# A change to a kernel

A Trainium2 kernel in raw Bass. Each change is traced through the code before it is run; then its result is given, and at the end why.

## The inputs

From the reference program:

~~~python
D_MODEL = 1024
BATCH = 1
SEQ = 256
DEPTH = 1
DEC_BATCH = 1
DEC_SEQ = 64
PAST_LEN = 512
CHUNK = 64
Q_BLOCK = 128
FOX_HD = 64
FOX_HEADS = (D_MODEL // 2) // FOX_HD
FOX_W = FOX_HEADS * FOX_HD
DIFF_HD = 64
DIFF_HEADS = (D_MODEL // 2) // (2 * DIFF_HD)
DIFF_W = DIFF_HEADS * 2 * DIFF_HD
MIX_WIDTH = FOX_W + DIFF_W
OFF_FQ = 0
OFF_FK = OFF_FQ + FOX_W
OFF_FV = OFF_FK + FOX_W
OFF_FF = OFF_FV + FOX_W
OFF_DQ = OFF_FF + FOX_HEADS
OFF_DK = OFF_DQ + DIFF_W
OFF_DV = OFF_DK + DIFF_W
IN_COLS = OFF_DV + DIFF_W
NUM_BUCKETS = 32
MAX_DISTANCE = 128
N_EXPERTS = 32
TOP_K = 4
D_FF = D_MODEL
SWIGLU_LIMIT = 7.0
SWIGLU_ALPHA = 1.702
PLE_DIM = 256
NORM_EPS = 1e-6
SUBLN_EPS = 1e-5
NEG_INF = -1e30
FORGET_BIAS_INIT = 2.0
kernel_name = "fox_diff_hybrid_moe_stream_step"
_drawn_inputs = setup_inputs
def setup_inputs(seed: int = 0) -> dict:
    key = jax.random.key(seed)
    ks = iter(jax.random.split(key, 40))
    f32 = jnp.float32
    def nrm(shape, scale=1.0):
        return jax.random.normal(next(ks), shape, f32) * scale
    inp = {}
    inp["x_prompt"] = nrm((BATCH, SEQ, D_MODEL))
    inp["x_sample"] = nrm((DEC_BATCH, DEC_SEQ, D_MODEL))
    inp["p_prompt"] = nrm((DEPTH, BATCH, SEQ, PLE_DIM))
    inp["p_sample"] = nrm((DEPTH, DEC_BATCH, DEC_SEQ, PLE_DIM))
    inp["cache_fox_k"] = nrm((DEPTH, DEC_BATCH, PAST_LEN, FOX_HEADS, FOX_HD))
    inp["cache_fox_v"] = nrm((DEPTH, DEC_BATCH, PAST_LEN, FOX_HEADS, FOX_HD))
    inp["cache_fox_logf"] = jax.nn.log_sigmoid(FORGET_BIAS_INIT + nrm((DEPTH, DEC_BATCH, PAST_LEN, FOX_HEADS)))
    inp["cache_diff_k"] = nrm((DEPTH, DEC_BATCH, PAST_LEN, DIFF_HEADS, 2, DIFF_HD))
    inp["cache_diff_v"] = nrm((DEPTH, DEC_BATCH, PAST_LEN, DIFF_HEADS, 2 * DIFF_HD))
    inp["g_mix"] = 1.0 + nrm((DEPTH, D_MODEL), 0.02)
    inp["w_in"] = nrm((DEPTH, D_MODEL, IN_COLS), D_MODEL ** -0.5)
    inp["b_forget"] = FORGET_BIAS_INIT + nrm((DEPTH, FOX_HEADS), 0.1)
    inp["diff_lambda"] = nrm((DEPTH, 4, DIFF_HD), 0.1)
    inp["diff_subln_g"] = 1.0 + nrm((DEPTH, 2 * DIFF_HD), 0.02)
    inp["rel_bias_table"] = nrm((NUM_BUCKETS, DIFF_HEADS), 0.1)
    inp["w_o"] = nrm((DEPTH, MIX_WIDTH, D_MODEL), MIX_WIDTH ** -0.5)
    inp["g_ffn"] = 1.0 + nrm((DEPTH, D_MODEL), 0.02)
    inp["w_router"] = nrm((DEPTH, D_MODEL, N_EXPERTS), D_MODEL ** -0.5)
    inp["b_router"] = nrm((DEPTH, N_EXPERTS), 0.01)
    inp["w_gate"] = nrm((DEPTH, N_EXPERTS, D_MODEL, D_FF), D_MODEL ** -0.5)
    inp["b_gate"] = nrm((DEPTH, N_EXPERTS, D_FF), 0.01)
    inp["w_up"] = nrm((DEPTH, N_EXPERTS, D_MODEL, D_FF), D_MODEL ** -0.5)
    inp["b_up"] = nrm((DEPTH, N_EXPERTS, D_FF), 0.01)
    inp["w_down"] = nrm((DEPTH, N_EXPERTS, D_FF, D_MODEL), D_FF ** -0.5)
    inp["b_down"] = nrm((DEPTH, N_EXPERTS, D_MODEL), 0.01)
    inp["g_ple"] = 1.0 + nrm((DEPTH, D_MODEL), 0.02)
    inp["w_ple_gate"] = nrm((DEPTH, D_MODEL, D_MODEL), D_MODEL ** -0.5)
    inp["w_ple_proj"] = nrm((DEPTH, PLE_DIM, D_MODEL), PLE_DIM ** -0.5)
    inp["g_final"] = 1.0 + nrm((D_MODEL,), 0.02)
    return inp
def setup_inputs(seed=0):
    import zlib
    import numpy as np
    out = dict(_drawn_inputs(seed))
    spreads = {}
    factors = {'b_gate': 8.0, 'b_up': 8.0, 'b_down': 8.0, 'g_ple': 44.966, 'g_final': 7.454}
    for name, (base, spread) in spreads.items():
        noise = np.random.default_rng([zlib.crc32(name.encode()), seed]).standard_normal(out[name].shape)
        drawn = base * np.exp(spread * noise) if base else spread * noise
        out[name] = jnp.asarray(drawn.astype(out[name].dtype))
    for name, factor in factors.items():
        out[name] = (out[name] * factor).astype(out[name].dtype)
    return out
~~~

## The kernel

This version passes the check below. Parts that the changes do not touch are left out, as marked.

~~~python
from contextlib import ExitStack
import itertools
import math
import numpy as np
import concourse.bass as bass
from concourse import mybir
F32 = mybir.dt.float32
BF16 = mybir.dt.bfloat16
I32 = mybir.dt.int32
U32 = mybir.dt.uint32
ALU = mybir.AluOpType
ACT = mybir.ActivationFunctionType
AXX = mybir.AxisListType.X
P = 128
D = 1024
DC = D // P
SEQ, DEC, PAST = 256, 64, 512
NTOK = SEQ + DEC
ROWS = [128, 128, 64]
COL = [64, 192, 0]
NT = 3
FH, HD = 8, 64
DH = 4
GW = 512
CHUNK = 64
OFF_FF = 3 * GW
NEG = -1e30
SCALE = 1.0 / math.sqrt(HD)
LAMBDA_INIT = 0.8 - 0.6 * math.exp(-0.3 * 0)
EPS, SUB_EPS = 1e-6, 1e-5
NE, TOPK = 32, 4
LIMIT, ALPHA = 7.0, 1.702
NB, MAXD = 32, 128
KEYS = PAST + NTOK
SLOTS = 64
RUNS = NTOK // SLOTS
EXTRA = NTOK * TOPK // (SLOTS + 1) + 1
STATIC = 4
DOUBLES = (6, 18)
ND = len(DOUBLES)
BASE = NE + ND
RIDERS = tuple(d + k + 1 for k, d in enumerate(DOUBLES))
ITEMS = BASE + EXTRA
COLS = ITEMS + 2
FAR = 4096
RING = 8
PPI = 6
GROUP = 4
LAST = (4, 5, 6, 7, 0, 1)
QC = 4
CHUNK_SLOTS = 8
SC = [(0, 128), (128, 384), (384, 960)]
SW = 960
BC = [(512, 640), (384, 640), (0, 576)]
BW = 640
def t5_ranges():
    nb, me = NB // 2, NB // 4
    rels = list(range(-(PAST + P - 1), P))
    out = []
    for rel in rels:
        n = abs(rel)
        nf = np.float32(max(n, me))
        large = me + int(np.float32(np.log(nf / np.float32(me)) / np.float32(math.log(MAXD / me))) * np.float32(nb - me))
        b = (nb if rel > 0 else 0) + (n if n < me else min(large, nb - 1))
        if out and out[-1][0] == b:
            out[-1][2] = rel
        else:
            out.append([b, rel, rel])
    return out, rels[0]
def build(nc, A, O):
    ctx = ExitStack()
    with ctx:
        def sb(name, shape, dt=F32):
            return ctx.enter_context(nc.sbuf_tensor(name, shape, dt))
        def sem(name):
            return ctx.enter_context(nc.semaphore(name))
        ps = ctx.enter_context(nc.psum_tensor("ps", [P, 8, 512], F32))
        psf = ps[:, :, :].rearrange("p b n -> p (b n)")
        ring = sb("ring", [P, RING, DC * 512])
        X = sb("X", [P, NT, D])
        H = sb("H", [P, NT, D])
        hT = sb("hT", [P, DC, NTOK])
        area = sb("area", [P, 9216])
        def piece4(slot):
            return ring[:, slot, :].rearrange("p (c n) -> p c n", c=QC)
        def piece(slot):
            return ring[:, slot, :].rearrange("p (c n) -> p c n", c=DC)
        qT = [area[:, x * 1280:(x + 1) * 1280].rearrange("p (m n) -> p m n", m=4) for x in range(2)]
        kT = [area[:, 2560 + x * 3328:2560 + (x + 1) * 3328].rearrange("p (m n) -> p m n", m=4) for x in range(2)]
        kcache = [ring[:, 5, x * 2048:(x + 1) * 2048].rearrange("p (t n) -> p t n", t=4) for x in range(2)]
        vnew = [ring[:, 5, x * 1536:(x + 1) * 1536].rearrange("p (t n) -> p t n", t=3) for x in range(2)]
        vcache = [ring[:, 6, x * 2048:(x + 1) * 2048].rearrange("p (t n) -> p t n", t=4) for x in range(2)]
        relb = ring[:, 7, 0:4 * BW].rearrange("p (h n) -> p h n", h=4)
        o = 4 * BW
        upto = ring[:, 7, o:o + 576]
        o += 576
        causal = ring[:, 7, o:o + BW]
        o += BW
        dlam = ring[:, 7, o:o + 256]
        S = ring[:, 1, 0:4 * SW].rearrange("p (b n) -> p b n", b=4)
        PTs = ring[:, 2, 0:1408].rearrange("p (b n) -> p b n", b=2)
        logs = ring[:, 2, 1408:1408 + 2 * KEYS].rearrange("p (b n) -> p b n", b=2)
        krow = [ring[:, 0, x * 1536:(x + 1) * 1536].rearrange("p (t n) -> p t n", t=3) for x in range(2)]
        CT = ring[0:FH, 5, 3072:3072 + KEYS]
        a = 0
        def cut(n):
            nonlocal a
            a += n
            return area[:, a - n:a]
        tokT = cut(GW).rearrange("p (c n s) -> p c n s", c=QC, n=2)
        actT = cut(GW).rearrange("p (c n s) -> p c n s", c=QC, n=2)
        tok_rows, gate, sig, up, act, yrow = [cut(GW) for _ in range(6)]
        past_rows = a
        bias32 = area[0:3 * NE, 0:3 * D]
        bparts = cut(3 * D // 2)[0:3 * NE, :].bitcast(BF16).rearrange("p (r n) -> p r n", r=3)
        sel = cut(SLOTS // 2)[0:3 * NE, :].bitcast(BF16)
        ident_e = cut(NE)[0:3 * NE, :]
        pick = cut(NT * SLOTS).rearrange("p (t n) -> p t n", t=NT)
        iota_s = cut(SLOTS)
        posm = cut(NT * NE).rearrange("p (t n) -> p t n", t=NT)
        slotv = cut(NT * NE).rearrange("p (t n) -> p t n", t=NT)
        place = cut(NT * NE).rearrange("p (t n) -> p t n", t=NT)
        slotc = cut(NT)
        iota_e = cut(NE)
        L = cut(NT * NE).rearrange("p (t n) -> p t n", t=NT)
        masks = cut(TOPK * NT * NE).rearrange("p (k t n) -> p k t n", k=TOPK, t=NT)
        mask = masks[:, TOPK - 1]
        first = cut(COLS)
        mask4 = cut(NT * P).rearrange("p (t n) -> p t n", t=NT)
        pair_of = cut(P)
        thr = cut(1)
        eid = cut(1)
        need = cut(1)
        rank = cut(1)
        pairs = cut(EXTRA)
        iota_x = cut(EXTRA)
        tabf = cut(COLS)
        tokT_2 = cut(GW).rearrange("p (c n s) -> p c n s", c=QC, n=2)
        score, order, swap = cut(NE), cut(NE), cut(NE)
        here, there = cut(NE), cut(NE)
        two = cut(8)
        moved = cut(4)
        row_of = cut(1)
        covered = cut(1)
        loadf = cut(COLS)
        wcol = cut(NT)
        wpart = cut(NT * TOPK).rearrange("p (t n) -> p t n", t=NT)
        prow = area[:, 9216 - NT * 256:9216].rearrange("p (t n) -> p t n", t=NT)
        assert a <= 9216 - NT * 256 and all(d % GROUP == GROUP - 2 for d in DOUBLES)
        ident = sb("ident", [P, P])
        below = sb("below", [P, P])
        ones = sb("ones", [P, P])
        grow = sb("grow", [24, P])
        gT = sb("gT", [P, 24])
        wff = sb("wff", [P, DC, FH])
        wr = sb("wr", [P, DC, NE])
        br = sb("br", [P, NE])
        bf = sb("bf", [P, FH])
        subg = sb("subg", [P, P])
        z = sb("z", [P, 4, NT * FH])
        LF = sb("LF", [P, NT, FH])
        LC = sb("LC", [P, 4, FH])
        cq = sb("cq", [P, NT, FH])
        tabT = sb("tabT", [DH, NB])
        ss = sb("ss", [P, 4, NT])
        half = sb("half", [P, 12])
        ssd = sb("ssd", [P, NT, DH])
        mx = sb("mx", [P, 16, NT])
        rs = sb("rs", [P, 16, NT])
        ri = sb("ri", [P, 16, NT])
        cc = sb("cc", [P, DH, NT])
        lam = sb("lam", [P, 4])
        top = sb("top", [P, NT, 8])
        topi = sb("topi", [P, NT, 8], U32)
        topf = sb("topf", [P, NT, 8])
        w4 = sb("w4", [P, NT, TOPK])
        wsum = sb("wsum", [P, 4, NT])
        tok4 = sb("tok4", [P, NT])
        rowtab = sb("rowtab", [P, COLS], U32)
        rowi = sb("rowi", [P, 1], U32)
        far = sb("far", [P, 1])
        gE = sb("gE", [P, 2, QC])
        itemtab = sb("itemtab", [1, COLS], I32)
        loadtab = sb("loadtab", [1, COLS], I32)
# ... lines 185 to 205 left out
        yscr = nc.dram_tensor("expert_rows", [NTOK * TOPK * 2, GW], F32, kind="Internal").ap()
        cscr = nc.dram_tensor("running_logs", [FH, KEYS], F32, kind="Internal").ap()
        rvec = nc.dram_tensor("rel_vector", [DH, 768], F32, kind="Internal").ap()
        rscr = nc.dram_tensor("rel_by_distance", [DH, P, 769], F32, kind="Internal").ap()
# ... lines 210 to 235 left out
        pick_ok, sel_ok, rows_ps, num_ps, rows_sb, rownum_ok = [sem(n) for n in ("pick_ok", "sel_ok", "rows_ps", "num_ps", "rows_sb", "rownum_ok")]
# ... lines 237 to 249 left out
        OFF_D = OFF_FF + FH
        OFF = {(1, "q"): OFF_D, (1, "k"): OFF_D + GW, (1, "v"): OFF_D + 2 * GW, (0, "q"): 0, (0, "k"): GW, (0, "v"): 2 * GW}
        PRODUCTS = [(1, "q", 0), (1, "k", 0),
# ... lines 253 to 259 left out
        BEFORE, EARLY = 2, 7
        FILL = [5, 2, 3, 3, 3, 2, 2, 0, 0]
        FILLED = [BEFORE + sum(FILL[:p]) for p in range(len(FILL) + 1)]
        assert FILLED[-1] == len(PRODUCTS)
        CHUNKS = [i for i, (x, kind, m) in enumerate(PRODUCTS) if kind != "v"]
        def product_bank(i):
            return (4, 7, 4, 7, 5, 6, 4)[i] if i < EARLY else 7
        def bank_before(i):
            return max([k for k in range(i) if product_bank(k) == product_bank(i)], default=None)
        def chunk(k):
            o = (k % CHUNK_SLOTS) * DC * P
            return chunks[:, o:o + DC * P].rearrange("p (c n) -> p c n", c=DC)
        def out_bank(i):
            return 6 + (i % 2 if i >= 8 else 0)
        def score_bank(u):
            return 2 * (u % 2)
        OUT_PRE = 10 * 16
# ... lines 277 to 279 left out
        UNITS = [(1, u // 2, u % 2) for u in range(8)] + [(0, h // 2, h % 2) for h in range(8)]
        OUTS = [(2 * i, 2 * i + 1) for i in range(DH)] + [(8 + h,) for h in range(FH)]
        OUT_OF = {u: i for i, us in enumerate(OUTS) for u in us}
        NU, NO = len(UNITS), len(OUTS)
        PAIRS = NU // 2
        LAST_FILL = 6
        def outs_of(p):
            return [i for i, us in enumerate(OUTS) if 0 <= p < PAIRS and us[0] // 2 == p]
        def lin(i, m, a=0):
            reg, c, step = i
            return c * m + a if reg is None else reg * (step * m) + (c * m + a)
        def item(i, d=0):
            return (i[0], i[1] + d, i[2])
        def at(c):
            return (None, c, 1)
        def slot_of(q):
            return q % RING
        TAIL = (0, 2, 1)
        def gate_bank(t):
            return (0, 2, 6)[t]
        SIDE = ((2, None, 5), (0, 0, 0), (0, 1, 1), (1, 0, 2), (1, 1, 5))
        def side_result(t, h):
            return ple_pair if h is None else hflat[:, t * D + h * GW:t * D + (h + 1) * GW]
        def side(t, h):
            if t < 2:
                return side_result(t, h)
            return ple_pair[0:DEC, :] if h == 0 else ple_low
        SIDE_BANKS = (5, 4)
        FIRST = at(0)
        G_BANK, U_BANK, Y_BANK, ROWS_BANK, TOK_BANK, ACT_BANK, TAB_BANK, NUM_BANK = range(8)
        POS_BANKS, COUNT_BANK = (5, 5, 3), 4
        def down(tile, n):
            return tile[n * SLOTS:(n + 1) * SLOTS, :]
        @block.sync
        def _(sp):
# ... lines 315 to 320 left out
            def load_chunk(k):
                x, kind, m = PRODUCTS[CHUNKS[k]]
                o = OFF[x, kind] + m * P
                sp.dma_start(chunk(k), w_in[:, :, o:o + P]).then_inc(wqk[k % CHUNK_SLOTS], 16)
            def load_values(x):
                sp.dma_start(wv, w_in[:, :, OFF[x, "v"]:OFF[x, "v"] + GW]).then_inc(wv_in, 16)
# ... lines 327 to 333 left out
            def load(e, s, slot):
                src = wexp[s // 2][bass.ds(e, 1), s % 2].rearrange("a p c n -> (a p) c n") if not isinstance(e, int) else wexp[s // 2][e, s % 2]
                sp.dma_start(piece4(slot), src).then_inc(wst[slot], 16)
            def load_logs(h):
                if h >= 2:
                    sp.wait_ge(s_sb, 2 * DH + h - 1)
                sp.dma_start(logs[:, h % 2, :], cscr[h:h + 1, :].to_broadcast([P, KEYS])).then_inc(logs_in[h % 2], 16)
# ... lines 341 to 372 left out
            for q in (3, 4):
                load(0, q, q)
            for q in range(RING, GROUP * PPI):
                sp.wait_ge(piece_used, q - RING + 1)
                load(q // PPI, q % PPI, slot_of(q))
            sp.wait_ge(items_ok, 1)
            def loaded(i):
                return sp.value_load(loadtab[0:1, bass.ds(lin(i, 1), 1)], min_val=0, max_val=NE - 1)
            def load_all(ld):
                e = loaded(ld)
                for s in range(PPI):
                    sp.wait_ge(piece_used, lin(ld, PPI, s + 1 - RING))
                    load(e, s, slot_of(ld[1] * PPI + s))
            with sp.Fori(1, NE // GROUP - 1) as j:
                for d in range(GROUP):
                    load_all((j, d, GROUP))
            for c in range(NE - GROUP, NE - 2):
                load_all(at(c))
            nl = sp.value_load(cnti[0:1, 0:1], min_val=NE - 1, max_val=NE + EXTRA - 1)
            with sp.Fori(NE - 2, nl + 1) as j:
                e = loaded((j, 0, 1))
                for s in range(PPI):
                    sp.wait_ge(piece_used, lin((j, 0, 1), PPI, s + 1 - PPI))
                    load(e, s, LAST[s])
            def rows_back(t):
                r = ROWS[t]
                src = yscr[2 * t * P * TOPK:2 * (t * P + r) * TOPK, :].rearrange("(p k h) n -> p k (h n)", k=TOPK, h=2)
                sp.wait_ge(piece_used, nl * PPI + (t + 1))
                for k in range(TOPK):
                    sp.dma_start(Yg[t][0:r, k, :], src[:, k, :]).then_inc(yg[t][k], 16)
# ... lines 403 to 416 left out
        def _(pool):
            g = nc.gpsimd
            n = 0
            def link(ins):
                nonlocal n
                n += 1
                ins.then_inc(pool_seq, 1)
                pool.wait_ge(pool_seq, n)
            def tri(tile, base, width, op, fill):
                return g.affine_select(out=tile, in_=tile, compare_op=op, fill=fill, base=base,
                                       pattern=[[1, width]], channel_multiplier=-1)
# ... lines 428 to 438 left out
            def power(tile, width, scale, eps, src_sem, src_n, dst_sem):
                pool.wait_ge(src_sem, src_n)
                link(g.tensor_scalar(tile, tile, scale, eps, ALU.mult, ALU.add))
                g.tensor_tensor(tile, tile, half[0:tile.shape[0], 0:width], ALU.pow).then_inc(dst_sem, 1)
            def norm_power(k, t):
                n = t if k < 2 else TAIL.index(t)
                power(ss[0:ROWS[t], k, t:t + 1], 1, 1.0 / D, EPS, sumsq, NT * k + n + 1, rstd_ok)
# ... lines 446 to 498 left out
            pool.sem_inc(yrow_free, 1)
            with pool.Fori(0, n1) as i:
                pool.wait_ge(rowi_ok, i + 1)
                pool.wait_ge(y_sb, i + 1)
# ... lines 503 to 512 left out
        def _(act_e):
            s = nc.scalar
            n = 0
            def link(ins):
                nonlocal n
                n += 1
                ins.then_inc(act_seq, 1)
                act_e.wait_ge(act_seq, n)
            for i, nm in enumerate(("g_mix", "g_ffn", "g_ple")):
                s.dma_start(grow[8 * i:8 * i + 8, :], A[nm][0].rearrange("(c p) -> c p", p=P)).then_inc(g_in, 16)
            with nc.allow_non_contiguous_dma(reason="128 table entries, transposed"):
                s.dma_start(tabT[:, :], A["rel_bias_table"].rearrange("b h -> h b")).then_inc(tab_in, 16)
            def squares(k, t):
                r = ROWS[t]
                out = H[0:r, t, :] if k < 2 else Yg[t][0:r, k - 2, :]
                s.activation(out, X[0:r, t, :], ACT.Square, accum_out=ss[0:r, k, t:t + 1]).then_inc(sumsq, 1)
            def evac_T(k, gi):
                for j, c in enumerate((4, 5, 6, 7, 0, 1, 2, 3)):
                    act_e.wait_ge(hT_ps, DC * k + j + 1)
                    s.activation(hT[:, c, :], ps[:, c, 0:NTOK], ACT.Copy, scale=gT[:, 8 * gi + c:8 * gi + c + 1]).then_inc(hT_sb, 1)
# ... lines 533 to 565 left out
            def evac_PT(i):
                act_e.wait_ge(pt_ps, i + 1)
                if i >= 2:
                    act_e.wait_ge(o_ps, i - 1)
                s.activation(PTs[:, i % 2, 0:384], ps[:, 4, 0:384], ACT.Copy)
                s.activation(PTs[:, i % 2, 384:640], ps[:, 5, 0:256], ACT.Copy)
                s.activation(PTs[0:64, i % 2, 640:704], ps[0:64, 5, 256:320], ACT.Copy).then_inc(pt_sb, 1)
            def evac_O(i):
                act_e.wait_ge(o_ps, i + 1)
                w, c0 = (P, GW + i * P) if i < DH else (HD, (i - DH) * HD)
                for t in range(NT):
                    r = ROWS[t]
                    u = OUTS[i][0]
                    last = s.activation(H[0:r, t, c0:c0 + w], ps[0:r, out_bank(i), t * P:t * P + w], ACT.Copy,
                                        scale=ri[0:r, u, t:t + 1])
                last.then_inc(o_sb, 1)
            def exponents(u):
                act_e.wait_ge(s_sb, u + 1)
                for t in range(NT):
                    r = ROWS[t]
                    v = S[0:r, u % 4, SC[t][0]:SC[t][1]]
                    last = s.activation(v, v, ACT.Exp, bias=mx[0:r, u, t:t + 1], accum_out=rs[0:r, u, t:t + 1])
                last.then_inc(exp_ok, 1)
# ... lines 589 to 620 left out
            def side_rows(n):
                t, h, b = SIDE[n]
                act_e.wait_ge(pj_ps, n + 1)
                s.activation(side_result(t, h), ps[:, b, :], ACT.Copy).then_inc(pj_sb, 1)
# ... lines 625 to 631 left out
            def token_rows(i):
                act_e.wait_ge(rows_ps, lin(i, 1, 1))
                s.activation(tok_rows, ps[:, ROWS_BANK, :], ACT.Copy).then_inc(rows_sb, 1)
            def gate_sigmoid(i):
                act_e.wait_ge(g_sb, lin(i, 1, 1))
                s.activation(sig, gate, ACT.Sigmoid, scale=ALPHA).then_inc(sig_ok, 1)
            def act_columns(i):
                act_e.wait_ge(actT_ps, lin(i, 1, 1))
                s.activation(actT.rearrange("p c n s -> p (c n s)"), ps[:, ACT_BANK, :], ACT.Copy).then_inc(actT_ok, 1)
            def down_rows(i):
                act_e.wait_ge(yrow_free, lin(i, 1, 1))
                s.activation(yrow, ps[:, Y_BANK, :], ACT.Copy).then_inc(y_sb, 1)
            def trip(i, ld=None):
                gate_sigmoid(i)
                token_rows(item(i, 1))
                act_columns(i)
                act_e.wait_ge(piece_used, lin(ld or i, PPI, 6))
                down_rows(i)
            def double(k):
                a, b = at(RIDERS[k] - 1), at(RIDERS[k])
                token_rows(b)
                gate_sigmoid(a)
                gate_sigmoid(b)
                act_columns(a)
                token_rows(item(b, 1))
                act_e.wait_ge(lane_ps, 3 * k + 3)
                down_rows(a)
                act_columns(b)
                act_e.wait_ge(piece_used, PPI * DOUBLES[k] + 6)
                down_rows(b)
            token_rows(FIRST)
# ... lines 663 to 666 left out
            n1 = nl + ND
            with act_e.Fori(0, DOUBLES[0] - 1) as j:
                trip((j, 1, 1))
            double(0)
            with act_e.Fori(DOUBLES[0], DOUBLES[1] - 1) as j:
                trip((j, 2, 1), (j, 1, 1))
            double(1)
            with act_e.Fori(DOUBLES[1], nl - 1) as j:
                trip((j, 3, 1), (j, 1, 1))
            last = (nl, ND, 1)
# ... lines 677 to 683 left out
            def evac_tile(t):
                r = ROWS[t]
                act_e.wait_ge(hT_ps, 2 * DC + TAIL.index(t) + 1)
                for c in range(4 if t == 0 else DC):
                    src = ps[:, 4 + c // 4, (c % 4) * P:(c % 4) * P + r]
                    ins = s.activation(tailT[:, c, COL[t]:COL[t] + r], src, ACT.Copy, scale=gT[:, 16 + c:17 + c])
                ins.then_inc(hT_sb, 1)
            def sigmoid(t, h):
                r = ROWS[t]
                n = TAIL.index(t)
                act_e.wait_ge(gt_ps, 2 * n + h + 1)
                if t < 2:
                    act_e.wait_ge(rstd_ok, 2 * NT + n + 1)
                src = ps[0:r, gate_bank(t) + h, :] if t < 2 else down(ps[:, gate_bank(t), :], h)
                s.activation(tsig[0:r, h * GW:(h + 1) * GW], src, ACT.Sigmoid, scale=ss[0:r, 2, t:t + 1] if t < 2 else 1.0).then_inc(tg_ok, 1)
            def tail_squares(k, t):
                act_e.wait_ge((x2_ok, x3_ok)[k - 2], TAIL.index(t) + 1)
                squares(k, t)
# ... lines 702 to 717 left out
        def _(pe):
            T = nc.tensor
            def mm(out, lhsT, rhs, first, last):
                return T.matmul(out, lhsT, rhs, start=first, stop=last)
# ... lines 722 to 724 left out
            def rows_to_T(k, order, guard):
                for c in order:
                    guard(c)
                    for t in range(NT):
                        r = ROWS[t]
                        last = T.transpose(ps[:, c, COL[t]:COL[t] + r], H[0:r, t, c * P:(c + 1) * P], ident[0:r, 0:r])
                    last.then_inc(hT_ps, 1)
            def cached_keys(x, guard):
                pe.wait_ge(kc_in[x], 16)
                for m in range(4):
                    guard(m)
                    for t in range(4):
                        last = T.transpose(ps[:, 4 * x + m, t * P:(t + 1) * P], kcache[x][:, t, m * P:(m + 1) * P], ident[:, :])
                    last.then_inc(kc_ps, 1)
# ... lines 739 to 813 left out
            def transpose_probs(i):
                pe.wait_ge(prob_ok, i + 1)
                if i >= 1:
                    pe.wait_ge(pt_sb, i)
                B = S[:, OUTS[i][0] % 4, :]
                for j in range(3):
                    T.transpose(ps[:, 4, j * P:(j + 1) * P], B[:, j * P:(j + 1) * P], ident[:, :])
                for j in range(4):
                    T.transpose(ps[:, 5, j * DEC:(j + 1) * DEC], B[0:DEC, 384 + j * P:384 + (j + 1) * P], ident[0:DEC, 0:DEC])
                T.transpose(ps[0:DEC, 5, 4 * DEC:5 * DEC], B[0:DEC, 896:960], ident[0:DEC, 0:DEC]).then_inc(pt_ps, 1)
            def values(i):
# ... lines 825 to 831 left out
                PT = PTs[:, i % 2, :]
# ... lines 833 to 838 left out
            def new_key_rows():
                pe.wait_ge(u_sb, len(PRODUCTS))
                pe.wait_ge(s_sb, NU)
                for g8 in range(8):
                    x, m = g8 // 4, g8 % 4
                    if g8 >= 4:
                        pe.wait_ge(kr_sb, 2 * (g8 - 3))
                    for t in range(NT):
                        r = ROWS[t]
                        last = T.transpose(ps[0:r, g8 % 4, t * P:(t + 1) * P], kT[x][:, m, PAST + COL[t]:PAST + COL[t] + r], ident[:, :])
                    last.then_inc(kr_ps, 1)
# ... lines 850 to 874 left out
            def project_out(t, h):
                r = ROWS[t]
                for c in range(DC):
                    last = mm(ps[0:r, 2 * t + h, :], hT[:, c, COL[t]:COL[t] + r], wout[h][:, c, :], c == 0, c == DC - 1)
                last.then_inc(wo_ps, 1)
            def project_out_sample():
                for c in range(DC):
                    for h in range(2):
                        last = mm(down(ps[:, 4, :], h), hT[:, c, 0:DEC], wout[h][:, c, :], c == 0, c == DC - 1)
                        if c == DC - 1:
                            last.then_inc(wo_ps, 1)
            def normed_to_T(t):
                r = ROWS[t]
                if t > 0:
                    pe.wait_ge(hn_sb, t)
                for c in range(DC):
                    pe.wait_ge(x1_ok, 2 * t + 1 + c // 4)
                    last = T.transpose(ps[:, 6 + c // 4, (c % 4) * P:(c % 4) * P + r], X[0:r, t, c * P:(c + 1) * P], ident[0:r, 0:r])
                last.then_inc(hn_ps, 1)
            def logits(t):
                r = ROWS[t]
                pe.wait_ge(hn_sb, t + 1)
                pe.wait_ge(x1_ok, t + 1)
                for c in range(DC):
                    last = mm(ps[0:r, t, 0:NE], hT[:, c, COL[t]:COL[t] + r], wr[:, c, :], c == 0, c == DC - 1)
                last.then_inc(lg_ps, 1)
            def side_columns():
                pe.wait_ge(tail_in[2], 32)
                for c in range(2):
                    for t in range(NT):
                        r = ROWS[t]
                        last = T.transpose(ps[:, SIDE_BANKS[c], COL[t]:COL[t] + r], prow[0:r, t, c * P:(c + 1) * P], ident[0:r, 0:r])
                last.then_inc(pT_ps, 1)
            def side_product(n):
                t, half_of, b = SIDE[n]
                r = ROWS[t]
                for c in range(2):
                    for h in range(2) if half_of is None else (half_of,):
                        out = down(ps[:, b, :], h) if half_of is None else ps[:, b, :]
                        last = mm(out, pT[:, c, COL[t]:COL[t] + r], wproj[:, c, h * GW:(h + 1) * GW], c == 0, c == 1)
                last.then_inc(pj_ps, 1)
# ... lines 916 to 936 left out
            def positions(t, t2):
                r = ROWS[t]
                pe.wait_ge(mask_ok, t2 + 1)
                return mm(ps[0:r, POS_BANKS[t], t * NE:(t + 1) * NE], (ones if t2 < t else below)[0:ROWS[t2], 0:r], mask[0:ROWS[t2], t2, :], t2 == 0, t2 == t)
            def counts(t):
                r = ROWS[t]
                pe.wait_ge(mask_ok, t + 1)
                return mm(ps[:, COUNT_BANK, NT * NE:NT * NE + 1], mask4[0:r, t, :], ones[0:r, 0:1], t == 0, t == NT - 1)
            pe.wait_ge(x1_ok, 2 * NT)
            pe.wait_ge(pj_sb, 1)
            for t, t2 in ((0, 0), (1, 0), (1, 1), (2, 0), (2, 1)):
                positions(t, t2)
            for t in range(NT):
                pe.wait_ge(mask_ok, t + 1)
                if t == 2:
                    counts(0)
                    counts(1)
                    positions(2, 2).then_inc(pos_ps, 1)
                last = mm(ps[:, TAB_BANK, 0:NE], ones[0:ROWS[t], :], mask[0:ROWS[t], t, :], t == 0, t == NT - 1)
            last.then_inc(tally_ps, 1)
            counts(2).then_inc(need_ps, 1)
            def gather(i):
                pe.wait_ge(pick_ok, lin(i, 1, 1))
                for t in range(NT):
                    r = ROWS[t]
                    for n in range(2):
                        last = mm(down(ps[:, ROWS_BANK, :], n), pick[0:r, t, :], H[0:r, t, n * GW:(n + 1) * GW], t == 0, t == NT - 1)
                last.then_inc(rows_ps, 1)
                for t in range(NT):
                    r = ROWS[t]
                    for n in range(2):
                        last = mm(down(ps[:, NUM_BANK, 0:1], n), pick[0:r, t, :], slotc[0:r, t:t + 1], t == 0, t == NT - 1)
                last.then_inc(num_ps, 1)
            def columns_of(rows, b):
                for c in range(QC):
                    last = T.transpose(ps[:, b, c * P:(c + 1) * P], rows[:, c::QC], ident[:, :])
                return last
            def tokens(i):
                pe.wait_ge(rows_sb, lin(i, 1, 1))
                columns_of(tok_rows, TOK_BANK).then_inc(tokT_ps, 1)
            def bias(r, b):
                for n in range(2):
                    mm(down(ps[:, b, :], n), sel, bparts[:, r, n * GW:(n + 1) * GW], True, False)
            def rows_of(ld, s, stat, b):
                w = piece4(slot_in(ld, s))
                for c in range(QC):
                    for n in range(2):
                        last = mm(down(ps[:, b, :], n), stat[:, c, s % 2, :], w[:, c, n * GW:(n + 1) * GW], False, s % 2 == 1 and c == QC - 1)
                return last
            def slot_in(ld, s):
                return LAST[s] if ld[2] == 1 and ld[0] is not None else slot_of(ld[1] * PPI + s)
            def wait_piece(ld, s):
                reg, c, step = ld
                if reg is None:
                    pe.wait_ge(wst[slot_in(ld, s)], 16 * ((c * PPI + s) // RING + 1))
                elif step == GROUP:
                    pe.wait_ge(wst[slot_in(ld, s)], reg * (16 * GROUP * PPI // RING) + 16 * ((c * PPI + s) // RING + 1))
                else:
                    pe.wait_ge(wst[LAST[s]], reg * 16 + 16 * (((NE - 2) * PPI + s) // RING + 1 + c - (NE - 2)))
            def product(ld, s, stat, b):
                wait_piece(ld, s)
                rows_of(ld, s, stat, b).then_inc(piece_used, 1)
            def trip(i, ld=None):
                ld = ld or i
                pe.wait_ge(tok_ok, lin(i, 1, 1))
                pe.wait_ge(sel_ok, lin(ld, 1, 1))
                bias(0, G_BANK)
                product(ld, 0, tokT, G_BANK)
                if i is FIRST:
                    tables()
                product(ld, 1, tokT, G_BANK)
                bias(1, U_BANK)
                product(ld, 2, tokT, U_BANK)
                product(ld, 3, tokT, U_BANK)
                if i is FIRST:
                    pe.wait_ge(pj_sb, 5)
                else:
                    pe.wait_ge(y_sb, lin(i, 1))
                bias(2, Y_BANK)
                gather(item(i, 1))
                pe.wait_ge(act_ok, lin(i, 1, 1))
                columns_of(act, ACT_BANK).then_inc(actT_ps, 1)
                tokens(item(i, 1))
                pe.wait_ge(actT_ok, lin(i, 1, 1))
                product(ld, 4, actT, Y_BANK)
                product(ld, 5, actT, Y_BANK)
            def double(k):
                a, b = at(RIDERS[k] - 1), at(RIDERS[k])
                ld = at(DOUBLES[k])
                pe.wait_ge(tok_ok, a[1] + 1)
                pe.wait_ge(sel_ok, ld[1] + 1)
                bias(0, G_BANK)
                wait_piece(ld, 0)
                rows_of(ld, 0, tokT, G_BANK)
                gather(b)
                wait_piece(ld, 1)
                rows_of(ld, 1, tokT, G_BANK).then_inc(lane_ps, 1)
                tokens(b)
                bias(0, TAB_BANK)
                bias(1, U_BANK)
                pe.wait_ge(tok_ok, b[1] + 1)
                product(ld, 0, tokT_2, TAB_BANK)
                product(ld, 1, tokT_2, TAB_BANK)
                wait_piece(ld, 2)
                rows_of(ld, 2, tokT, U_BANK)
                wait_piece(ld, 3)
                rows_of(ld, 3, tokT, U_BANK).then_inc(lane_ps, 1)
                pe.wait_ge(g_sb, a[1] + 1)
                bias(1, G_BANK)
                product(ld, 2, tokT_2, G_BANK)
                product(ld, 3, tokT_2, G_BANK)
                pe.wait_ge(y_sb, a[1])
                bias(2, Y_BANK)
                pe.wait_ge(act_ok, a[1] + 1)
                columns_of(act, ACT_BANK).then_inc(actT_ps, 1)
                gather(item(b, 1))
                pe.wait_ge(actT_ok, a[1] + 1)
                wait_piece(ld, 4)
                rows_of(ld, 4, actT, Y_BANK)
                wait_piece(ld, 5)
                rows_of(ld, 5, actT, Y_BANK).then_inc(lane_ps, 1)
                pe.wait_ge(act_ok, b[1] + 1)
                columns_of(act, ACT_BANK).then_inc(actT_ps, 1)
                pe.wait_ge(y_sb, a[1] + 1)
                bias(2, Y_BANK)
                tokens(item(b, 1))
                pe.wait_ge(actT_ok, b[1] + 1)
                product(ld, 4, actT, Y_BANK)
                product(ld, 5, actT, Y_BANK)
            def tables():
                pe.wait_ge(pair_ok, 1)
                mm(ps[0:1, TAB_BANK, 128:128 + EXTRA], eid, pairs, True, True)
                mm(ps[:, TAB_BANK, 160:160 + EXTRA], pair_of, pairs, True, True).then_inc(table_ps, 1)
            side_product(3)
            pe.wait_ge(rows_ok, 2 * NT)
            gather(FIRST)
            side_product(4)
            pe.wait_ge(need_ok, 1)
            mm(ps[:, TAB_BANK, 100:101], below[:, :], need, True, True)
            mm(ps[0:1, TAB_BANK, 101:102], need, ones[:, 0:1], True, True).then_inc(rank_ps, 1)
            tokens(FIRST)
            pe.wait_ge(bias_part, 1)
            pe.wait_ge(pj_sb, 4)
            trip(FIRST)
            pe.wait_ge(items_ok, 1)
            nl = pe.value_load(cnti[0:1, 0:1], min_val=NE - 1, max_val=NE + EXTRA - 1)
            n1 = nl + ND
            for c in range(1, DOUBLES[0]):
                trip(at(c))
            double(0)
            trip(at(DOUBLES[0] + 2), at(DOUBLES[0] + 1))
            with pe.Fori(2, DOUBLES[1] // GROUP) as j:
                for d in range(GROUP):
                    trip((j, d + 1, GROUP), (j, d, GROUP))
            for c in range(DOUBLES[1] // GROUP * GROUP, DOUBLES[1]):
                trip(at(c + 1), at(c))
            double(1)
            trip(at(DOUBLES[1] + 3), at(DOUBLES[1] + 1))
            with pe.Fori(DOUBLES[1] // GROUP + 1, NE // GROUP - 1) as j:
                for d in range(GROUP):
                    trip((j, d + 2, GROUP), (j, d, GROUP))
            for c in range(NE - GROUP, NE - 2):
                trip(at(c + 2), at(c))
            with pe.Fori(NE - 2, nl) as j:
                trip((j, 2, 1), (j, 0, 1))
            def returned(t):
                r = ROWS[t]
                for h in range(2):
                    out = ps[:, (0, 6)[t] + h, :] if t < 2 else down(ps[:, Y_BANK, :], h)
                    last = mm(out, down(pickT, h)[:, COL[t]:COL[t] + r], down(yrow, h), True, True)
                last.then_inc(ret_ps, 1)
            def tile_to_T(t):
                r = ROWS[t]
                if t < 2:
                    pe.wait_ge(x2_ok, TAIL.index(t) + 1)
                else:
                    pe.wait_ge(rows_ok, 2 * NT + 1)
                rows = X[0:r, t, :] if t < 2 else rows2[0:r, :]
                for c in range(DC):
                    last = T.transpose(ps[:, 4 + c // 4, (c % 4) * P:(c % 4) * P + r], rows[:, c * P:(c + 1) * P], ident[0:r, 0:r])
                last.then_inc(hT_ps, 1)
            more = pe.value_load(cnti[0:1, 1:2], min_val=0, max_val=EXTRA)
            last_i, last_ld = (more, NE - 1 + ND, 1), (more, NE - 1, 1)
            pe.wait_ge(tok_ok, lin(last_i, 1, 1))
            pe.wait_ge(sel_ok, lin(last_ld, 1, 1))
            bias(0, G_BANK)
            product(last_ld, 0, tokT, G_BANK)
            pe.wait_ge(pickw_ok, 1)
            for t in range(NT):
                r = ROWS[t]
                for n in range(2):
                    last = mm(down(ps[:, TAB_BANK, COL[t]:COL[t] + r], n), pick[0:r, t, :], ident[0:r, 0:r], True, True)
            last.then_inc(pickT_ps, 1)
            product(last_ld, 1, tokT, G_BANK)
            bias(1, U_BANK)
            product(last_ld, 2, tokT, U_BANK)
            product(last_ld, 3, tokT, U_BANK)
            pe.wait_ge(y_sb, lin(last_i, 1))
            bias(2, Y_BANK)
            pe.wait_ge(act_ok, lin(last_i, 1, 1))
            columns_of(act, ACT_BANK).then_inc(actT_ps, 1)
            pe.wait_ge(actT_ok, lin(last_i, 1, 1))
            product(last_ld, 4, actT, Y_BANK)
            product(last_ld, 5, actT, Y_BANK)
            pe.wait_ge(pickT_sb, 1)
            pe.wait_ge(y_sb, lin(last_i, 1, 1))
            for t in range(NT):
                returned(t)
            def gate_half(t, h):
                r = ROWS[t]
                for c in range(DC):
                    if t == 0 and c == 4:
                        pe.wait_ge(dT_ok, 1)
                    last = mm(ps[0:r, gate_bank(t) + h, :], tailT[:, c, COL[t]:COL[t] + r], wple[:, c, h * GW:(h + 1) * GW], c == 0, c == DC - 1)
                last.then_inc(gt_ps, 1)
            tile_to_T(0)
            pe.wait_ge(hT_sb, 2 * DC + 1)
            pe.wait_ge(wple_in[0], 16)
            gate_half(0, 0)
            tile_to_T(2)
            pe.wait_ge(wple_in[1], 16)
            gate_half(0, 1)
            pe.wait_ge(hT_sb, 2 * DC + 2)
            for c in range(DC):
                if c == 4:
                    tile_to_T(1)
                for h in range(2):
                    last = mm(down(ps[:, gate_bank(2), :], h), tailT[:, c, 0:DEC], wple[:, c, h * GW:(h + 1) * GW], c == 0, c == DC - 1)
                    if c == DC - 1:
                        last.then_inc(gt_ps, 1)
            pe.wait_ge(hT_sb, 2 * DC + 3)
            gate_half(1, 0)
            gate_half(1, 1)
        @block.vector
        def _(dve):
            V = nc.vector
            n = 0
            def link(ins):
                nonlocal n
                n += 1
                ins.then_inc(dve_seq, 1)
                dve.wait_ge(dve_seq, n)
            def scaled_rows(k, t):
                r = ROWS[t]
                dve.wait_ge(rstd_ok, NT * k + t + 1)
                return V.tensor_scalar(H[0:r, t, :], X[0:r, t, :], ss[0:r, k, t:t + 1], None, ALU.mult)
            V.memset(z[:, 0, :], 0.0)
            V.memset(LF[:, :, :], 0.0)
            dve.wait_ge(gT_ps, 1)
            V.tensor_copy(gT[:, :], ps[:, 7, 0:24]).then_inc(gT_sb, 1)
            for t in range(NT):
                scaled_rows(0, t).then_inc(rows_ok, 1)
            for g8 in range(8):
                dve.wait_ge(kc_ps, g8 + 1)
                V.tensor_copy(kT[g8 // 4][:, g8 % 4, 0:PAST], ps[:, g8, :]).then_inc(kc_sb, 1)
            dve.wait_ge(small_in, 16 * 6)
            dve.wait_ge(ff_ps, 1)
            zz = z[:, 0, :].rearrange("p (t h) -> p t h", t=NT)
            for t in range(NT):
                r = ROWS[t]
                ins = V.tensor_tensor(zz[0:r, t, :], ps[0:r, 6, t * FH:(t + 1) * FH], bf[0:r, :], ALU.add)
            link(ins)
            V.scalar_tensor_tensor(z[:, 1, :], z[:, 0, :], -1.0, z[:, 0, :], ALU.mult, ALU.max).then_inc(zabs, 1)
            dve.wait_ge(lse, 1)
            V.scalar_tensor_tensor(LF[:, :, :].rearrange("p t h -> p (t h)"), z[:, 0, :], 0.0, z[:, 3, :], ALU.min, ALU.subtract).then_inc(lf_ok, 1)
            for i in range(2):
                ins = V.tensor_tensor(dlam[:, 128 * i:128 * i + 64], dlam[:, 128 * i:128 * i + 64], dlam[:, 128 * i + 64:128 * i + 128], ALU.mult)
            link(ins)
            V.tensor_reduce(lam[:, 0:2], dlam.rearrange("p (a n) -> p a n", a=2)[:, :, 0:64], AXX, ALU.add).then_inc(zabs, 1)
            dve.wait_ge(ct_ps, 1)
            V.tensor_copy(CT[:, 0:PAST], ps[0:FH, 5, :])
            V.tensor_copy(CT[:, PAST:KEYS], ps[0:FH, 6, 0:NTOK])
            V.tensor_copy(cq[:, 0:2, :].rearrange("p t h -> p (t h)"), ps[:, 6, NTOK:NTOK + 2 * FH])
            V.tensor_copy(cq[0:DEC, 2, :], ps[0:DEC, 6, NTOK + 2 * FH:NTOK + 3 * FH]).then_inc(ct_sb, 1)
            dve.wait_ge(lse, 2)
            link(V.tensor_tensor(lam[:, 0:1], lam[:, 3:4], lam[:, 2:3], ALU.subtract))
            link(V.tensor_scalar(lam[:, 1:2], lam[:, 0:1], -LAMBDA_INIT, None, ALU.add))
            link(V.tensor_scalar(subg[:, :], subg[:, :], 1.0 - LAMBDA_INIT, None, ALU.mult))
            dve.wait_ge(rel_in, 16)
            link(V.memset(relb[0:CHUNK, :, 576:640], NEG))
            def new_key_rows():
                for g8 in range(8):
                    x, m = g8 // 4, g8 % 4
                    dve.wait_ge(kr_ps, g8 + 1)
                    V.tensor_copy(krow[x][:, 0:2, m * P:(m + 1) * P],
                                  ps[:, g8 % 4, 0:2 * P].rearrange("p (t n) -> p t n", t=2)).then_inc(kr_sb, 1)
                    V.tensor_copy(krow[x][0:DEC, 2, m * P:(m + 1) * P], ps[0:DEC, g8 % 4, 2 * P:3 * P]).then_inc(kr_sb, 1)
            def scores(u):
                x, m, hb = UNITS[u]
                dve.wait_ge(s_ps, u + 1)
                if u >= 4:
                    dve.wait_ge(pt_ps, OUT_OF[u - 4] + 1)
                o = 512 * score_bank(u)
                h = u - 2 * DH
                if x == 0:
                    dve.wait_ge(logs_in[h % 2], 16 * (h // 2 + 1))
                for t in range(NT):
# ... lines 1234 to 1312 left out
            def add_out(t, h):
                r = ROWS[t]
                dve.wait_ge(wo_ps, 2 * t + h + 1)
                src = ps[0:r, 2 * t + h, :] if t < 2 else down(ps[:, 4, :], h)
                V.tensor_tensor(X[0:r, t, h * GW:(h + 1) * GW], src, X[0:r, t, h * GW:(h + 1) * GW], ALU.add).then_inc(x1_ok, 1)
            def normed_T(t):
                r = ROWS[t]
                dve.wait_ge(hn_ps, t + 1)
                V.tensor_tensor(hT[:, :, COL[t]:COL[t] + r], psf[:, 6 * 512:8 * 512].rearrange("p (c n) -> p c n", n=P)[:, :, 0:r],
                                gT[:, 8:16].unsqueeze(2).to_broadcast([P, DC, r]), ALU.mult).then_inc(hn_sb, 1)
# ... lines 1323 to 1371 left out
            def picks(i, e):
                V.tensor_copy(slotc, slotv[:, :, bass.ds(e, 1)].rearrange("p t a -> p (t a)"))
                for t in range(NT):
                    r = ROWS[t]
                    ins = V.tensor_scalar(pick[0:r, t, :], iota_s[0:r, :], posm[0:r, t, bass.ds(e, 1)], first[0:r, bass.ds(lin(i, 1), 1)],
                                          ALU.subtract, ALU.is_equal)
                ins.then_inc(pick_ok, 1)
            def selected(e):
                V.tensor_copy(sel, ident_e[:, bass.ds(e, 1)].to_broadcast([3 * NE, SLOTS])).then_inc(sel_ok, 1)
            def row_table(i):
                dve.wait_ge(num_ps, lin(i, 1, 1))
                V.tensor_scalar(rowtab[:, bass.ds(lin(i, 1), 1)], ps[:, NUM_BANK, 0:1], 2.0, far[:, 0:1], ALU.mult, ALU.add).then_inc(rownum_ok, 1)
            def token_columns(i, tokT=tokT):
                dve.wait_ge(tokT_ps, lin(i, 1, 1))
                g = gE[:, :, :].rearrange("p h c -> p c h").unsqueeze(3).to_broadcast([P, QC, 2, SLOTS])
                V.tensor_tensor(tokT, ps[:, TOK_BANK, :].rearrange("p (c n s) -> p c n s", c=QC, n=2), g, ALU.mult).then_inc(tok_ok, 1)
            def expert_of(i):
                return i[1] if i[0] is None and i[1] < STATIC else dve.value_load(itemtab[0:1, bass.ds(lin(i, 1), 1)], min_val=0, max_val=NE - 1)
            def gate_rows(i, b):
                V.tensor_scalar(gate, ps[:, b, :], LIMIT, None, ALU.min).then_inc(g_sb, 1)
                dve.wait_ge(sig_ok, lin(i, 1, 1))
                V.tensor_tensor(gate, gate, sig, ALU.mult)
            def act_rows(i, b):
                V.tensor_scalar(up, ps[:, b, :], LIMIT, -LIMIT, ALU.min, ALU.max).then_inc(up_sb, 1)
                dve.wait_ge(up_sb, lin(i, 1, 1))
                V.scalar_tensor_tensor(act, up, 1.0, gate, ALU.add, ALU.mult).then_inc(act_ok, 1)
            def row_numbers(i):
                dve.wait_ge(yrow_free, lin(i, 1, 1))
                V.tensor_copy(rowi[:, 0:1], rowtab[:, bass.ds(lin(i, 1), 1)]).then_inc(rowi_ok, 1)
            def trip(i, ld=None):
                ld = ld or i
                dve.wait_ge(piece_used, lin(ld, PPI, 2))
                gate_rows(i, G_BANK)
                dve.wait_ge(piece_used, lin(ld, PPI, 4))
                act_rows(i, U_BANK)
                row_table(item(i, 1))
                picks(item(i, 2), expert_of(item(i, 2)))
                selected(expert_of(item(i, 1)))
                token_columns(item(i, 1))
                row_numbers(i)
            def double(k):
                a, b = at(RIDERS[k] - 1), at(RIDERS[k])
                after = item(b, 1)
                row_table(b)
                picks(after, expert_of(after))
                dve.wait_ge(lane_ps, 3 * k + 1)
                V.tensor_scalar(gate, ps[:, G_BANK, :], LIMIT, None, ALU.min).then_inc(g_sb, 1)
                token_columns(b, tokT_2)
                dve.wait_ge(sig_ok, a[1] + 1)
                V.tensor_tensor(gate, gate, sig, ALU.mult)
                dve.wait_ge(lane_ps, 3 * k + 2)
                act_rows(a, U_BANK)
                row_numbers(a)
                dve.wait_ge(act_ok, a[1] + 1)
                dve.wait_ge(piece_used, PPI * DOUBLES[k] + 2)
                gate_rows(b, TAB_BANK)
                dve.wait_ge(piece_used, PPI * DOUBLES[k] + 4)
                dve.wait_ge(actT_ps, a[1] + 1)
                act_rows(b, G_BANK)
                row_table(after)
                picks(item(after, 1), expert_of(item(after, 1)))
                token_columns(after)
                selected(expert_of(after))
                row_numbers(b)
            picks(FIRST, 0)
            selected(0)
            def exchange(place, e):
                V.tensor_scalar(swap, iota_e, float(place), None, ALU.is_equal)
                V.tensor_scalar(there, order, e, None, ALU.is_equal)
                V.tensor_scalar(moved[:, 0:1], order[:, place:place + 1], -1.0, e, ALU.mult, ALU.add)
                link(V.tensor_scalar(moved[:, 1:2], order[:, place:place + 1], e, None, ALU.subtract))
                link(V.scalar_tensor_tensor(here, swap, moved[:, 0:1], order, ALU.mult, ALU.add))
                link(V.scalar_tensor_tensor(order, there, moved[:, 1:2], here, ALU.mult, ALU.add))
# ... lines 1445 to 1465 left out
            for k in range(ND):
                exchange(DOUBLES[k], two[:, k:k + 1])
            V.tensor_copy(tabf[0:1, BASE:ITEMS], ps[0:1, TAB_BANK, 128:128 + EXTRA])
            V.tensor_copy(loadf[0:1, NE:NE + EXTRA], ps[0:1, TAB_BANK, 128:128 + EXTRA])
            V.memset(tabf[0:1, ITEMS:COLS], 0.0)
            V.memset(loadf[0:1, NE + EXTRA:COLS], 0.0)
            V.tensor_copy(loadf[0:1, 0:NE], order[0:1, :])
            starts = (0,) + tuple(d + 1 for d in DOUBLES) + (NE,)
            for k in range(ND + 1):
                lo, hi = starts[k], starts[k + 1]
# ... lines 1476 to 1492 left out
            n0 = n
            with dve.Fori(0, DOUBLES[0] - 1) as j:
                trip((j, 1, 1))
            double(0)
            with dve.Fori(DOUBLES[0], DOUBLES[1] - 1) as j:
                trip((j, 2, 1), (j, 1, 1))
            double(1)
            with dve.Fori(DOUBLES[1], nl - 1) as j:
                trip((j, 3, 1), (j, 1, 1))
            last, last_ld = (nl, ND, 1), (nl, 0, 1)
# ... lines 1503 to 1524 left out
            def tlink(ins):
                nonlocal cnt_tail
                cnt_tail += 1
                ins.then_inc(dve_seq, 1)
                dve.wait_ge(dve_seq, n0 + cnt_tail)
            def combine(t):
                r = ROWS[t]
                for k in range(TOPK):
                    dve.wait_ge(yg[t][k], 16)
                    ins = V.scalar_tensor_tensor(X[0:r, t, :], Yg[t][0:r, k, :], w4[0:r, t, k:k + 1], X[0:r, t, :], ALU.mult, ALU.add)
                    if k < TOPK - 1:
                        tlink(ins)
                return ins
            def add_returned(t):
                r = ROWS[t]
                dve.wait_ge(ret_ps, t + 1)
                for h in range(2):
                    src = ps[0:r, (0, 6)[t] + h, :] if t < 2 else down(ps[:, Y_BANK, :], h)
                    ins = V.tensor_tensor(X[0:r, t, h * GW:(h + 1) * GW], src, X[0:r, t, h * GW:(h + 1) * GW], ALU.add)
                return ins
            def close(t):
                r = ROWS[t]
                dve.wait_ge(rstd_ok, 3 * NT + TAIL.index(t) + 1)
                V.scalar_tensor_tensor(H[0:r, t, :], X[0:r, t, :], ss[0:r, 3, t:t + 1], gfin[0:r, :], ALU.mult, ALU.mult).then_inc(rows_ok, 1)
            def side_gate(t, h):
                r = ROWS[t]
                c = slice(h * GW, (h + 1) * GW)
                dve.wait_ge(tg_ok, 2 * TAIL.index(t) + h + 1)
                tlink(V.tensor_tensor(tsig[0:r, c], side(t, h), tsig[0:r, c], ALU.mult))
                return V.tensor_tensor(X[0:r, t, c], tsig[0:r, c], X[0:r, t, c], ALU.add)
# ... lines 1555 to 1577 left out
RE = {"cache_fox_k": "a b (t p) h d -> p (a b t) (h d)", "cache_fox_v": "a b (t p) h d -> p (a b t) (h d)",
      "cache_diff_k": "a b (t p) h m d -> p (a b t) (h m d)", "cache_diff_v": "a b (t p) h d -> p (a b t) (h d)"}
_INS = ["x_prompt", "x_sample", "p_prompt", "p_sample", "cache_fox_k", "cache_fox_v", "cache_fox_logf", "cache_diff_k",
# ... lines 1581 to 1583 left out
_OUTS = [("y_prompt", (1, SEQ, D)), ("y_sample", (1, DEC, D)),
# ... lines 1585 to 1588 left out
_SHAPES = {"fk": (FH, HD), "fv": (FH, HD), "dk": (DH, 2, HD), "dv": (DH, 2 * HD)}
def kernel(**inputs):
    import concourse.bacc as bacc
    from concourse.bass_utils import run_bass_kernel_spmd as run
    nc = bacc.Bacc("TRN2", target_bir_lowering=False, num_devices=1)
    arrays, ins, outs = {}, {}, {}
    for name in _INS:
        arr = np.ascontiguousarray(inputs[name])
        arrays["in_" + name] = arr
        ins[name] = nc.dram_tensor("in_" + name, arr.shape, F32, kind="ExternalInput").ap()
    for name, shape in _OUTS:
        outs[name] = nc.dram_tensor("out_" + name, shape, F32, kind="ExternalOutput").ap()
# ... lines 1601 to 1610 left out
~~~

## The check

Each version is built for the chip and then run in the instruction-level simulator with its race detector on. The run must end, and the outputs must be finite and agree with the reference within bounds. A version can fail by a data race, a semaphore race, a deadlock, NaN or inf, wrong values, a read of memory that it has not written, or a refusal by the build. The simulator fills memory that was never written with NaN and refuses most reads of bytes that still belong to an earlier tile.

## Change 1, to the kernel above

~~~diff
--- before.py
+++ after.py
@@ -36,7 +36,7 @@
 RUNS = NTOK // SLOTS
 EXTRA = NTOK * TOPK // (SLOTS + 1) + 1
 STATIC = 4
-DOUBLES = (6, 18)
+DOUBLES = (10, 22)
 ND = len(DOUBLES)
 BASE = NE + ND
 RIDERS = tuple(d + k + 1 for k, d in enumerate(DOUBLES))
~~~

### Trace

1. The diff has one hunk: `DOUBLES` goes from `(6, 18)` to `(10, 22)`. No buffer or bank is named. It feeds `RIDERS` (from (7, 20) to (11, 24)), the `all(d % GROUP == GROUP - 2 ...)` assertion, the `exchange` places, `starts`, the split of the trips on the PE, activation and vector queues, and the waits on `piece_used` in `double`. `ND`, `BASE`, `COLS` and every shape are unchanged.

2. Does the assertion stop the build? 10 % 4 = 2 and 22 % 4 = 2, and GROUP - 2 = 2. The assertion holds. `ND` stays 2, so no allocation grows. `exchange(DOUBLES[k], ...)` slices `order` at columns 10 and 22, inside its 32.

3. Vector queue. Item 0 comes before or inside unprinted lines. `Fori(0, 9)` runs `trip((j,1,1))`, items 1 to 9. `double(0)` has a = at(10), b = at(11), load 10. `Fori(10, 21)` runs items 12 to 22 with loads 11 to 21. `double(1)` has a = 23, b = 24, load 22. `Fori(22, nl - 1)` begins at item 25, load 23. Every item is handled once.

4. Activation queue. The loop bounds are the same expressions: items 1 to 9, double 10/11, items 12 to 22, double 23/24, then 25 onward. This side agrees with the vector side.

5. Sync queue. `Fori(1, NE // GROUP - 1)` covers loads 4 to 27, then 28 and 29, then `Fori(NE - 2, nl + 1)`. It does not depend on `DOUBLES`. Each load waits `piece_used` at least q - 7 for piece q.

6. PE queue, first part. `for c in range(1, DOUBLES[0])` gives items and loads 1 to 9. `double(0)` takes load 10. `trip(at(DOUBLES[0] + 2), at(DOUBLES[0] + 1))` is item 12, load 11. By then 12 loads are consumed and `piece_used` is 72.

7. PE queue, next loop: `with pe.Fori(2, DOUBLES[1] // GROUP) as j`. Its lower bound is the literal 2. Before the change it gave j = 2, 3, loads 8 to 15, directly after load 7. Now it is `Fori(2, 5)`: j = 2, 3, 4, loads 8 to 19, items 9 to 20. Is the start of 8 right after load 11? No: the next load should be 12. Loads 8 to 11 with items 9 to 12 are issued again.

8. The tail of that part is right: `range(20, 22)` gives loads 20 and 21, items 21 and 22; then `double(1)`, `trip(at(25), at(23))`, and `Fori(6, 7)` gives loads 24 to 27. Only the first loop start is wrong.

9. Does some wait hold the extra trip back? At j = 2, d = 0 it waits `tok_ok` for lin(i,1,1) = 10 and `sel_ok` for 9. Trip 12 already required `tok_ok` at 13 and `sel_ok` at 12, so both pass. `wait_piece` asks wst[0] for 2 * 48 + 16 = 112, the seventh load of slot 0, piece 48; this was met long before. `y_sb` for 9, `act_ok` for 10 and `actT_ok` for 10 also pass. Nothing stalls.

10. What does the extra trip touch? `bias(0, G_BANK)` reads `sel`. The vector engine, after `act_rows(12)`, runs `selected(expert_of(item 13))`, writing `sel`, with only its own queue before it. The PE did wait `act_ok` 13 in trip 12, but that comes before this write. The wait that would order them, `sel_ok` 13, is absent. The same holds for `tokT`: `product(ld, 0, tokT, G_BANK)` reads it while `token_columns(13)` may write it, and `tok_ok` 14 is not awaited.

11. Ring slots. `product` reads slot (0 * 6 + 0) % 8 = 0. Piece 72, of load 12, also goes to slot 0, and its DMA waits only `piece_used` 65. It can be writing the slot while the PE reads it: the PE has not awaited wst[0] at 16 * 10. The Trainium skill's DMA page says only the full completion count shows that data has landed. This is a third unordered pair.

12. Later effects: each extra trip adds 6 to `piece_used`, 1 to `rows_ps`, `num_ps`, `tokT_ps` and `actT_ps`. Other engines and the loader are thereby released early, up to 24 pieces. This frees rather than blocks them, so no deadlock precedes the unordered accesses. Results would also be wrong.

13. Weighing: the faults are the unordered reads of `sel`, `tokT` and ring slot 0 in the first repeated trip, then wrong accumulation and counts out of step. The missing waits hold on every schedule, and the race detector meets them before any output comparison. The forecast is a data race.

Verdict before the run: it fails with a data race (chance of passing: 2 in 100).

### Result

The version failed with a data race.

~~~text
RaceCondition: Single-core race (core 0)
READ(area) without proper synchronization with prior op WRITE(area) which is DVE instruction #581, but this READ is only synchronized with DVE instructions through #575.
Prior Instruction I-5931 : DVE TensorCopy out=[dt.bfloat16@area_set+11264:[[18432, 96], [1, 64]]] in=[dt.float32@area_set:R[DVE_tmp_5936][[9216, 96], [0, 64]]]  update:S[sel_ok]++1
Current Instruction I-3321 :  PE Matmult wait:S[sel_ok]>=R[PE_tmp_3318] out=[dt.float32@ps_set:[[4096, 64], [1, 512]]] in=[dt.bfloat16@area_set+8192:[[18432, 96], [1, 512]], dt.bfloat16@area_set+11264:[[18432, 96], [1, 64]]] start_tensor_calc=True stop_tensor_calc=False tile_size=(128, 64) tile_position=(0, 0) 
~~~

## Trying a fix

Steps 7 and 10 found it: the TensorCopy I-5931, DVE instruction #581, writes `sel`, and PE Matmult I-3321, `bias(0, G_BANK)`, reads it, ordered only through #575. The literal 2 in `pe.Fori(2, DOUBLES[1] // GROUP)` must become `DOUBLES[0] // GROUP + 1`.

~~~diff
--- before.py
+++ after.py
@@ -1086,5 +1086,5 @@
             double(0)
             trip(at(DOUBLES[0] + 2), at(DOUBLES[0] + 1))
-            with pe.Fori(2, DOUBLES[1] // GROUP) as j:
+            with pe.Fori(DOUBLES[0] // GROUP + 1, DOUBLES[1] // GROUP) as j:
                 for d in range(GROUP):
                     trip((j, d + 1, GROUP), (j, d, GROUP))
~~~

The bound becomes 3, so the loop takes loads 12 to 19 with items 13 to 20, directly after load 11 and item 12. `sel_ok`, `tok_ok` and the `wst` counts fit again, and no trip repeats. For (6, 18) the expression gives 2, as before. No space is added. The remaining risk is a fixed place or count in left-out lines, such as the choice behind `two`; the other printed bounds follow `DOUBLES`. Chance of passing: 91 in 100.

The patched version passed the check.

The run confirms that with the loop start at 3 the check passes; it was not run on a chip. The patch cures the fault: the PE's trips for loads 8 to 11 are not repeated, and both doubles stay at 10 and 22, so no part of the change is given up. The forecast's "the other printed bounds follow `DOUBLES`" is too wide: `pe.Fori(NE - 2, nl)` follows `NE`, and needs no mending.

## Why change 1 failed

The rule comes from the code: each engine must walk the same loads and items, because a threshold in `trip` puts a read after the writes up to the one made for its own load or item, and not after a later write. With `DOUBLES = (6, 18)` the literal 2 was right, since 6 // 4 + 1 = 2, and each trip then awaited its own `sel` and `tokT`. A chip would be harmed too, because the Trainium skill's page "Trainium Architecture — The Big Picture" says that the engines synchronize only through semaphores, and four repeated trips leave the PE's items and `piece_used` out of step.

The trace in hindsight. The verdict before the run was right. Steps 7 and 10 decided it: the fixed loop start and the stale `sel_ok` threshold. Step 10 says the write of `sel` comes "with only its own queue before it"; in fact `row_table(item(i, 1))` precedes it and waits `num_ps` 14, raised by the PE's `gather` in trip 12. That wait does not order the repeated read after the write, so the finding stands. The result settles the `sel` pair. The `tokT` and ring slot 0 pairs of steps 10 and 11 and the early releases of step 12 are not run as separate faults. The patched version has none of them: it goes straight to load 12 and waits `sel_ok` 13, `tok_ok` 14 and `wst[0]` 160 there.

To carry over. When a constant that splits a schedule shared by several engines moves, recompute every loop bound on each engine, literals above all, and check that the load and item sequence has no repeat or gap against the other engines.
